# A change to a kernel

A Trainium2 kernel in raw Bass for eight cores. Each change is traced through the code before it is run; then its result is given, and at the end why.

## The inputs

From the reference program:

~~~python
D_MODEL = 1024
BATCH = 1
SEQ = 128
DEPTH = 1
DEC_BATCH = 1
DEC_SEQ = 1024
PAST_LEN = 128
GRID_W = 64
N_ATT_HEADS = 8
ATT_HEAD_DIM = 64
ATT_WIDTH = N_ATT_HEADS * ATT_HEAD_DIM
WIN_ROWS = 8
WIN_COLS = 16
N_ML_HEADS = 4
ML_HEAD_DIM = 128
ML_WIDTH = N_ML_HEADS * ML_HEAD_DIM
MIX_WIDTH = ATT_WIDTH + ML_WIDTH
N_GATES = 4 * N_ML_HEADS
PROJ_WIDTH = 3 * ATT_WIDTH + 4 * ML_WIDTH + N_GATES
ML_CHUNK = 64
D_FF = 2816
CONV_WIDTH = 3
ROPE_THETA = 10000.0
Q_BLOCK = 128
EPS = 1e-6
kernel_name = 'hybrid_natten_mlstm_prefix_dit_step'
_drawn_inputs = setup_inputs
def setup_inputs(seed: int = 0) -> dict:
    key = jax.random.key(seed)
    ks = jax.random.split(key, 26)
    f32 = jnp.float32
    def nrm(k, shape, s=1.0):
        return jax.random.normal(k, shape, f32) * s
    L = DEPTH
    i_bias = nrm(ks[0], (L, 2, 1, N_ML_HEADS), 0.1)
    f_bias = jnp.linspace(3.0, 6.0, N_ML_HEADS, dtype=f32) + nrm(ks[1], (L, 2, 1, N_ML_HEADS), 0.1)
    b_gate = jnp.concatenate([i_bias, f_bias], axis=2).reshape(L, N_GATES)
    return {
        'x_prompt': nrm(ks[2], (BATCH, SEQ, D_MODEL)),
        'x_sample': nrm(ks[3], (DEC_BATCH, DEC_SEQ, D_MODEL)),
        'cache_k': nrm(ks[4], (DEC_BATCH, L, PAST_LEN, N_ATT_HEADS, ATT_HEAD_DIM)),
        'cache_v': nrm(ks[5], (DEC_BATCH, L, PAST_LEN, N_ATT_HEADS, ATT_HEAD_DIM)),
        'state_C': nrm(ks[6], (DEC_BATCH, L, 2, N_ML_HEADS, ML_HEAD_DIM, ML_HEAD_DIM), 0.1),
        'state_n': nrm(ks[7], (DEC_BATCH, L, 2, N_ML_HEADS, ML_HEAD_DIM), 0.1),
        'state_m': nrm(ks[8], (DEC_BATCH, L, 2, N_ML_HEADS), 0.5),
        'c': nrm(ks[9], (DEC_BATCH, D_MODEL)),
        'c_ctx': nrm(ks[10], (D_MODEL,)),
        'w_mod': nrm(ks[11], (L, D_MODEL, 6 * D_MODEL), 0.5 * D_MODEL ** -0.5),
        'b_mod': nrm(ks[12], (L, 6 * D_MODEL), 0.02),
        'norm1_g': 1.0 + nrm(ks[13], (L, D_MODEL), 0.02),
        'norm2_g': 1.0 + nrm(ks[14], (L, D_MODEL), 0.02),
        'w_in': nrm(ks[15], (L, D_MODEL, PROJ_WIDTH), D_MODEL ** -0.5),
        'b_gate': b_gate,
        'q_norm_g': 1.0 + nrm(ks[16], (L, ATT_HEAD_DIM), 0.02),
        'k_norm_g': 1.0 + nrm(ks[17], (L, ATT_HEAD_DIM), 0.02),
        'rpb': nrm(ks[18], (L, N_ATT_HEADS, 2 * WIN_ROWS - 1, 2 * WIN_COLS - 1), 0.1),
        'ml_norm_g': 1.0 + nrm(ks[19], (L, ML_WIDTH), 0.02),
        'w_out': nrm(ks[20], (L, MIX_WIDTH, D_MODEL), MIX_WIDTH ** -0.5),
        'w_up': nrm(ks[21], (L, D_MODEL, 2 * D_FF), D_MODEL ** -0.5),
        'conv_w': nrm(ks[22], (L, CONV_WIDTH, 2 * D_FF), CONV_WIDTH ** -0.5),
        'conv_b': nrm(ks[23], (L, 2 * D_FF), 0.02),
        'w_down': nrm(ks[24], (L, D_FF, D_MODEL), D_FF ** -0.5),
    }
def setup_inputs(seed=0):
    import zlib
    import numpy as np
    out = dict(_drawn_inputs(seed))
    spreads = {}
    factors = {'cache_k': 4.542,
     'cache_v': 3.4,
     'state_C': 8.0,
     'state_n': 8.0,
     'state_m': 8.0,
     'norm2_g': 8.0,
     'q_norm_g': 8.0,
     'k_norm_g': 8.203,
     'rpb': 49.611,
     'ml_norm_g': 25.117,
     'conv_b': 8.0}
    for name, (base, spread) in spreads.items():
        noise = np.random.default_rng([zlib.crc32(name.encode()), seed]).standard_normal(out[name].shape)
        drawn = base * np.exp(spread * noise) if base else spread * noise
        out[name] = __import__('jax').numpy.asarray(drawn.astype(out[name].dtype))
    for name, factor in factors.items():
        out[name] = (out[name] * factor).astype(out[name].dtype)
    return out
~~~

## The kernel

This version passes the check below. Parts that the changes do not touch are left out, as marked.

~~~python
from contextlib import ExitStack
import concourse.bass as bass
from concourse import mybir
F32 = mybir.dt.float32
F32R = mybir.dt.float32r
ALU = mybir.AluOpType
ACT = mybir.ActivationFunctionType
AX = mybir.AxisListType
CORES = 8
P = 128
D = 1024
KT = D // P
CTX = 128
LAT = 1024
GRID_W = 64
GRID_H = LAT // GRID_W
WIN_ROWS, WIN_COLS = 8, 16
# ... lines 18 to 24 left out
FT = FF // P
EPS = 1e-6
NEG = -1e30
BLK = 512
# ... lines 29 to 33 left out
TOK = 8 * P
TT = TOK // P
# ... lines 36 to 42 left out
RB = 32
DIRS = ((0, 0), (1, RB))
FAR_RING = 4
SC1, SH1, G1, SC2, SH2, G2 = range(6)
# ... lines 47 to 53 stand in the diff
def stream_order():
    out, at = [], [0]
    def mod(*blocks):
        out.extend(("m", b, k) for k in range(KT) for b in blocks)
# ... lines 58 to 78 left out
STREAM = stream_order()
PLACE = {e: n for n, e in enumerate(STREAM)}
SPLITS = sum(1 for e in STREAM if e[0] == "w")
IN_AT = [GATE_N + IN_N * n for n in range(7)]
# ... lines 83 to 87 left out
    slot, before, last = [], [], {}
# ... lines 89 to 97 left out
def late_turn(i):
    return LATE_PAIRS.index(i - i % 2)
RAW_START = PLACE["m", 4, 0] // 2
RAW_END = (PLACE["w", OUT_AT + S_MIX] + R) // 2
RAW_PLACES = range(R // 2)
START_PLACES = range(R_END // 2, (R_END + R_START) // 2)
PAIR_SLOT, PAIR_BEFORE = pair_slots((len(STREAM) + 1) // 2, ((0, [*START_PLACES, *RAW_PLACES]), (RAW_START, RAW_PLACES), (RAW_END, range(R_END // 2))))
LATE_SLOT, LATE_BEFORE = pair_slots(len(LATE_PAIRS), ((0, range(S_MIX // 2)), (S_MIX // 2, range(S_END // 2))))
# ... lines 106 to 113 stand in the diff
    return sum(1 for j in range(i + 1) if which(j) == value)
class Links:
    def __init__(self, eng, sem):
        self.eng, self.sem, self.k = eng, sem, 0
# ... lines 118 to 121 left out
class Weights:
    def __init__(self, nc, ctx, io):
        self.io = io
        self.raw = ctx.enter_context(nc.sbuf_tensor("raw_slices", [P, R, BLK], F32))
        sem = lambda name: ctx.enter_context(nc.semaphore(name))
        self.raw_in = [sem(f"raw_in{j}") for j in range((R_END + R_START) // 2)]
        self.mod_used, self.mod_taken = sem("mod_used"), sem("mod_taken")
# ... lines 129 to 134 left out
    def early(self, nc, ctx):
        self.hi = ctx.enter_context(nc.sbuf_tensor("high_slices", [P, S, BLK], F32R))
        self.lo = ctx.enter_context(nc.sbuf_tensor("low_slices", [P, S, BLK], F32R))
# ... lines 138 to 143 left out
    def raw_at(self, place, n=1):
        at = 2 * PAIR_SLOT[place // 2] + place % 2
# ... lines 146 to 148 left out
        else:
            ring, at = (self.raw, at) if at < R else (self.raw_more, at - R)
        return ring[:, at:at + n, :] if n > 1 else ring[:, at, :]
    def late_pair(self, q):
        at = 2 * LATE_SLOT[q]
        (hi, lo), at = (self.late_parts[0], at) if at < S_MIX else (self.late_parts[1], at - S_MIX)
        return hi[:, at:at + 2, :], lo[:, at:at + 2, :]
    def parts(self, i, cols=slice(0, BLK)):
        if i < OUT_AT:
            return self.hi[:, i % S, cols], self.lo[:, i % S, cols]
        hi, lo = self.late_pair(late_turn(i))
        return hi[:, i % 2, cols], lo[:, i % 2, cols]
    def load(self, sp, until):
        while 2 * self.loaded < min(until, len(STREAM)):
            q = self.loaded
            before = PAIR_BEFORE[q]
            for e in [] if before is None else STREAM[2 * before:2 * before + 2]:
                if e[0] == "w" and whole(e[1]):
                    sp.wait_ge(self.released, e[1] + 1)
# ... lines 168 to 174 stand in the diff
            self.loaded += 1
    def wait_raw(self, eng, e):
        q = PLACE[e] // 2
        eng.wait_ge(self.raw_in[PAIR_SLOT[q]], 16 * PAIR_SLOT[:q + 1].count(PAIR_SLOT[q]))
        return self.raw_at(PLACE[e])
    def wait_low(self, eng, i):
        if i >= OUT_AT:
            eng.wait_ge(self.late_lo, late_turn(i) + 1)
        else:
            pool = early_on_pool(i)
            eng.wait_ge(self.lo_pool if pool else self.lo_dve, count(early_on_pool, i, pool))
    def act(self, act, slices):
        for i in slices:
            raw = self.wait_raw(act, ("w", i))
            if i >= S:
                act.wait_ge(self.released, i - S + 1)
            act.activation(self.parts(i)[0], raw, ACT.Copy).then_inc(self.hi_act, 1)
    def low(self, eng, i):
        eng.wait_ge(self.hi_act, i + 1)
        hi, lo = self.parts(i)
        return eng.tensor_tensor(lo, self.raw_at(PLACE["w", i]), hi.bitcast(F32), ALU.subtract)
# ... lines 196 to 203 left out
    def wait_late(self, eng, q):
        self.wait_raw(eng, ("w", LATE_PAIRS[q]))
        if LATE_BEFORE[q] is not None:
            eng.wait_ge(self.released, LATE_PAIRS[LATE_BEFORE[q]] + 2)
        return self.late_pair(q)[0], self.raw_at(PLACE["w", LATE_PAIRS[q]], 2)
    def late_act(self, act, pairs):
        for q in pairs:
            act.activation(*self.wait_late(act, q), ACT.Copy).then_inc(self.late_hi, 1)
    def late_low(self, eng, pairs):
        for q in pairs:
            eng.wait_ge(self.late_hi, q + 1)
            hi, lo = self.late_pair(q)
            eng.tensor_tensor(lo, self.raw_at(PLACE["w", LATE_PAIRS[q]], 2), hi.bitcast(F32), ALU.subtract).then_inc(self.late_lo, 1)
def pair(pe, out, a, b, first, last):
    n = out.shape[1] // 2
    low = lambda: pe.matmul(out[:, 0:n], a[1], b[:, 0, :], start=False, stop=False)
    if not first:
        low()
    mm = pe.matmul(out, a[0], b, start=first, stop=last)
    return low() if first else mm
def three(pe, out, a, b, first, last):
    pe.matmul(out, a[0], b[0], start=first, stop=False)
    pe.matmul(out, a[0], b[1], start=False, stop=False)
    return pe.matmul(out, a[1], b[0], start=False, stop=last)
def block_of(k):
    return range(IN_AT[k], IN_AT[k] + IN_N)
COLS = {}
for _name, _n in (("c", KT), ("b_mod", 6 * KT), ("gains", 2 * KT), ("b_gate", 1), ("qk_gain", 2), ("ml_gain", MH), ("m_init", 1),
                  ("flag", 1), ("edge", 1), ("conv_w", 3 * 2 * FT), ("conv_b", 2 * FT)):
    COLS[_name] = slice(sum(s.stop - s.start for s in COLS.values()), sum(s.stop - s.start for s in COLS.values()) + _n)
N_COLS = COLS["conv_b"].stop
MATS = {}
for _name, _n in (("ident", P), ("swap", P), ("pairs", P), ("cos_q", OWN), ("sin_q", OWN)):
    MATS[_name] = slice(sum(s.stop - s.start for s in MATS.values()), sum(s.stop - s.start for s in MATS.values()) + _n)
N_MATS = MATS["sin_q"].stop
def project(nc, io, keep, w, right):
    with ExitStack() as ctx, ExitStack() as far:
        def sb(name, shape, dt=F32):
            return ctx.enter_context(nc.sbuf_tensor(name, shape, dt))
        def ps(name, n):
            return ctx.enter_context(nc.psum_tensor(name, [P, n], F32))
        def sem(name):
            return ctx.enter_context(nc.semaphore(name))
        cols, mats, modc = keep["cols"], keep["mats"], keep["mod"]
        w.early(nc, ctx)
        space = right.enter_context(nc.sbuf_tensor("tokens", [P, TT * (MW + MH * HD)], F32, side="right"))
        xT = space[:, 0:KT * TOK].rearrange("p (k n) -> p k n", k=KT)
        keep["k_ml"] = k_ml = space[:, 0:TT * MW].rearrange("p (t n) -> p t n", t=TT)
        keep["v_ml"] = v_ml = space[:, TT * MW:].rearrange("p (t h n) -> p t h n", t=TT, h=MH)
        h_far = far.enter_context(nc.sbuf_tensor("pj_h_far", [P, KT, 2, FAR], F32R, side="right"))
        far.close()
        keep["kT"] = kT = right.enter_context(nc.sbuf_tensor("keysT", [P, HP, KEYS], F32, side="right"))
        keep["v_at"] = v_at = right.enter_context(nc.sbuf_tensor("values", [P, AT, AW], F32, side="right"))
# ... lines 257 to 269 left out
        lf, li, run, row_tmp = (scratch[0:RW, j * TOK:(j + 1) * TOK] for j in range(4))
        gain = sb("pj_gain", [P, KT])
        csilu = keep["csilu"]
        acc = [sb(f"pj_mod_acc{j}", [P, BLK]) for j in range(2)]
# ... lines 274 to 280 stand in the diff
        res = sb("pj_own_result", [RW, 3, OWN])
        nat = keep["qT"][0:RW, :, :, :].rearrange("p a h n -> p (a h n)")[:, 0:6 * P].rearrange("p (a n) -> p a n", a=3)
        tiny = sb("pj_tiny", [RW, 8])
        two = ps("pj_two", 2 * BLK)
        rows = ps("pj_rows", 2 * BLK)
        unit = [ps(f"pj_unit{j}", BLK) for j in range(3)]
        spare = ps("pj_spare", BLK)
# ... lines 288 to 298 left out
        far_summed = sem("pj_far_summed")
        far_rstd = sem("pj_far_rstd")
        far_scaled = sem("pj_far_scaled")
# ... lines 302 to 308 stand in the diff
        h_hi = sem("pj_h_hi")
        far_shifted = sem("pj_far_shifted")
        h_lo_near = sem("pj_h_lo_near")
# ... lines 312 to 341 left out
        act_link = sem("pj_act_link")
# ... lines 343 to 345 left out
        KV_BANKS = 5
        ones, ident = keep["ones"], mats[:, MATS["ident"]]
        def near_or_far(k, t):
            if t < NT:
                return [h_near[:, k, part, t * P:(t + 1) * P] for part in range(2)]
            return [h_far[:, k, part, t * P - NEAR:(t + 1) * P - NEAR] for part in range(2)]
        @block.sync
        def _(sp):
            def load_x(j, tokens, done):
                sp.dma_start(xT[:, 2 * j:2 * j + 2, tokens], io["xT"][:, 2 * j:2 * j + 2, tokens]).then_inc(done[j], 16)
            for j in range(4):
                load_x(j, slice(0, NEAR), near_in)
            w.load(sp, PLACE["m", 4, 0])
            for j in range(4):
                load_x(j, slice(NEAR, TOK), far_in)
            w.load(sp, PLACE["m", 10, 0] + R)
        @block.gpsimd
        def _(pool):
            link = Links(pool, pool_link)
            w.pool(pool, range(GATE_N + KT))
            pool.wait_ge(w.released, IN_AT[MK] + KT)
# ... lines 367 to 373 left out
        def wait_kv(eng, b, t):
            if t == TT - 1:
                eng.wait_ge(w.released, IN_AT[b] + KT)
            else:
                eng.wait_ge(kv_done, (TT - 1) * (b - MV) + t + 1)
# ... lines 379 to 386 stand in the diff
            a = [rows[:, 0:BLK], rows[:, BLK:], unit[0][:, :], spare[:, :]] if b == MO else [two[:, 0:BLK], two[:, BLK:], unit[1][:, :], unit[2][:, :]]
            return [x[:, 0:2 * OWN] for x in a]
        def rms_cuts():
            n = 2 * OWN
            return [(slice(0, n), unit[0][:, 0:n]), (slice(n, 2 * n), spare[:, 0:n])]
        def token_bank(t):
            return (rows[:, 0:BLK], rows[:, BLK:], two[:, BLK:])[t % 3]
        def wait_tile(eng, b, t, done):
            if t == NT - 1:
                eng.wait_ge(w.released, IN_AT[b] + KT)
            else:
# ... lines 398 to 421 stand in the diff
                pe.wait_ge(added, j + 1)
# ... lines 423 to 430 stand in the diff
                return three(pe, out, w.parts(i, at), (h[:, k, 0, tokens], h[:, k, 1, tokens]), first, last)
            def gates_near(ks):
                for k in ks:
                    if k % 4 == 0:
                        w.wait_low(pe, k // 4)
                    pe.wait_ge(h_lo_near, k + 1)
                    gate_product(rows[:, 0:BLK], slice(0, BLK), k, h_near, k == 0, k == KT - 1)
                    gate_product(rows[:, BLK:NEAR], slice(BLK, NEAR), k, h_near, k == 0, False)
            def gates_far():
                for k in range(KT):
                    pe.wait_ge(h_lo_far, k + 1)
                    mm = gate_product(rows[:, NEAR:TOK], slice(0, FAR), k, h_far, False, k == KT - 1)
                    if k % 4 == 3:
                        mm.then_inc(w.released, 1)
            def sum_far():
                pe.wait_ge(far_added, KT - 1)
                pe.wait_ge(mod_read, 4)
                pe.matmul(spare[:, P:P + FAR], ones[:, :], far_sum, start=True, stop=True).then_inc(far_summed, 1)
            def token_tile(b, t, bank, last, ks=range(KT)):
                for k in ks:
                    if t == 0:
                        w.wait_low(pe, IN_AT[b] + k)
                    mm = three(pe, bank, near_or_far(k, t), w.parts(IN_AT[b] + k), k == 0, k == KT - 1)
                    if last:
                        mm.then_inc(w.released, 1)
                return mm
            def kv_block(b, first=0, between=lambda t: None):
                for t in range(first, TT):
                    n = TT * (b - MV) + t
                    if n >= KV_BANKS:
                        pe.wait_ge(kv_read, n - KV_BANKS + 1)
                    mm = token_tile(b, t, kv_bank(n), t == TT - 1)
                    if t < TT - 1:
                        mm.then_inc(kv_done, 1)
                    between(t)
            def own_block(b):
                for k in range(KT):
                    w.wait_low(pe, IN_AT[b] + k)
                    for c, bank in enumerate(own_banks(b)):
                        at = slice(c * P, c * P + P)
                        mm = pair(pe, bank, w.parts(IN_AT[b] + k, at), h_near[:, k, :, 0:OWN], k == 0, k == KT - 1)
# ... lines 472 to 477 left out
            def ak_turn(t):
                pe.wait_ge(ak_scaled, t + 1)
                if t >= 2:
                    pe.wait_ge(ak_read, t - 1)
# ... lines 482 to 505 stand in the diff
                pe.wait_ge(weigh, 1)
                pe.wait_ge(own_rows, 1)
                for t in range(1, TT):
                    pe.transpose(rows[:, (t - 1) * RW:t * RW], run[:, t * P:(t + 1) * P], ident[0:RW, 0:RW])
                for t in range(2):
# ... lines 511 to 517 stand in the diff
                    turn_weights()
            kv_block(MK, 0, beside_keys)
            pe.wait_ge(kv_read, 2 * TT - 1)
            own_block(MQ)
            pe.wait_ge(kv_read, 2 * TT)
            pe.wait_ge(turned_read, 1)
            pe.wait_ge(mod_read, 8)
# ... lines 525 to 533 left out
            for t in range(NT):
                wait_bank(t)
                mm = token_tile(AK, t, token_bank(t), t == NT - 1)
# ... lines 537 to 546 left out
            for t in range(NT):
                wait_bank(NT + t)
                mm = token_tile(AV, t, token_bank(NT + t), t == NT - 1)
# ... lines 550 to 553 left out
                if t == 1:
                    mod_columns(8)
                if t == NT - 1:
                    mod_columns(9)
        @block.scalar
        def _(act):
# ... lines 560 to 562 left out
            act.activation(csilu[:, :], cols[:, COLS["c"]], ACT.Silu).then_inc(silu_c, 1)
            for k in range(KT):
                act.wait_ge(near_in[k // 2], 16)
                if k >= 2:
                    act.wait_ge(added, k // 2)
                act.activation(sq[k % 2], xT[:, k, 0:NEAR], ACT.Square).then_inc(squared, 1)
# ... lines 569 to 576 stand in the diff
                act.wait_ge(hi_done, k + 1)
                act.activation(xT[:, k, tokens], xT[:, k, tokens], ACT.Identity, **at).then_inc(done, 1)
            def near(k):
                act.wait_ge(scaled, k + 1)
                act.wait_ge(gained, k // (KT // 2) + 1)
                set_h(k, slice(0, NEAR), h_near, h_hi, h_set)
# ... lines 583 to 594 left out
            for to, name in ((mats[:, :], "mats"), (cos[:, :, :, :], "cos"), (sin[:, :, :, :], "sin"), (keep["pick"][:, :, :], "pick")):
# ... lines 596 to 608 left out
            link.wait(act.activation(rstd[:, NEAR:], spare[:, P:P + FAR], ACT.Ln, scale=1.0 / D, bias=keep["eps"][:, 0:1]))
            act.activation(rstd[:, NEAR:], rstd[:, NEAR:], ACT.Exp, scale=-0.5).then_inc(far_rstd, 1)
            for k in range(KT):
                act.wait_ge(far_scaled, k + 1)
                set_h(k, slice(NEAR, TOK), h_far, far_hi, far_shifted)
            for to, name in ((li, "mask_i"), (lf, "mask_f")):
                act.dma_start(to, io[name]).then_inc(small_in, 16)
            def take_v(t):
                n = t
                wait_kv(act, MV, t)
                act.wait_ge(ones_set, 2)
                act.activation(v_ml[:, t, :, 0:MD], kv_bank(n).rearrange("p (h n) -> p h n", h=MH), ACT.Copy).then_inc(kv_read, 1)
            def take_k(t):
                n = TT + t
# ... lines 623 to 625 left out
                act.activation(k_raw[t % 2], kv_bank(n), ACT.Copy, scale=MD ** -0.5).then_inc(kv_read, 1)
# ... lines 627 to 629 left out
            link.wait(act.activation(row_tmp, row_tmp, ACT.Exp, scale=-1.0))
# ... lines 631 to 633 left out
            for t in range(4, TT - 1):
                take_v(t)
            w.act(act, block_of(MK))
            take_v(TT - 1)
# ... lines 638 to 642 left out
            act.activation(keep["rows"][:, 0:OWN], nat[:, 1, 0:OWN], ACT.Copy, scale=-1.0).then_inc(own_exp, 1)
            act.activation(keep["rows"][:, OWN:2 * OWN], nat[:, 1, 0:OWN], ACT.Exp, scale=-1.0, bias=tiny[:, 4:5]).then_inc(own_exp, 1)
            act.activation(keep["rows"][:, 2 * OWN:3 * OWN], nat[:, 2, 0:OWN], ACT.Exp, scale=-1.0).then_inc(own_exp, 1)
            for t in range(TT - 1):
                take_k(t)
            w.act(act, block_of(MQ))
            take_k(TT - 1)
            w.act(act, block_of(MO))
            act.wait_ge(w.released, IN_AT[MQ] + KT)
            for c, bank in enumerate(own_banks(MQ)):
                act.activation(keep["q_ml"][:, c, :], bank[:, 0:OWN], ACT.Copy).then_inc(own_read, 1)
            w.act(act, block_of(AQ))
            act.wait_ge(w.released, IN_AT[MO] + KT)
            for c, bank in enumerate(own_banks(MO)):
                act.activation(keep["o_gate"][:, c, :], bank[:, 0:OWN], ACT.Copy).then_inc(own_read, 1)
            w.act(act, block_of(AK))
            act.wait_ge(w.released, IN_AT[AQ] + KT)
            act.wait_ge(k_rope, TT)
            for c, bank in enumerate(own_banks(AQ)):
                act.activation(q_raw[:, c * OWN:(c + 1) * OWN], bank[:, 0:OWN], ACT.Copy).then_inc(own_read, 1)
# ... lines 663 to 669 left out
            def take_ak(t):
                act.wait_ge(ak_turned, t + 1)
                act.activation(kT[:, :, t * P:(t + 1) * P], unit[1 + t % 2][:, :].rearrange("p (h n) -> p h n", h=HP), ACT.Identity,
                               scale=cols[:, COLS["qk_gain"]][:, 1:2]).then_inc(ak_read, 1)
            def take_av(t):
                wait_tile(act, AV, t, av_done)
                act.activation(v_at[:, t, :], token_bank(NT + t), ACT.Copy).then_inc(av_read, 1)
# ... lines 677 to 680 left out
            for at, bank in rms_cuts():
                op = act.activation(rms_r[:, at], bank, ACT.Ln, scale=1.0 / AD, bias=keep["eps"][:, 0:1])
            link.wait(op)
            act.activation(rms_r, rms_r, ACT.Exp, scale=-0.5).then_inc(rms_rstd, 1)
# ... lines 685 to 695 left out
        def _(dve):
# ... lines 697 to 699 left out
            dve.memset(ones[:, :], 1.0).then_inc(ones_set, 1)
            dve.memset(nat[:, :, :], 0.0)
            dve.memset(keep["qT"][AD:P, 0, :, :], 0.0)
            dve.wait_ge(silu_c, 1)
            def mod_block(b, ks=range(KT)):
# ... lines 705 to 711 stand in the diff
                        dve.tensor_scalar(to, raw, csilu[:, 0:1], None, ALU.mult).then_inc(w.mod_used, 1)
                    else:
                        dve.wait_ge(w.mod_used, turn * KT + k)
                        dve.scalar_tensor_tensor(out=to, in0=raw, scalar=csilu[:, k:k + 1], in1=to, op0=ALU.mult, op1=ALU.add).then_inc(w.mod_used, 1)
            for j in range(KT // 2):
                dve.wait_ge(squared, 2 * j + 2)
                if j >= 2:
# ... lines 719 to 725 stand in the diff
                dve.tensor_tensor(xT[:, k, 0:NEAR], xT[:, k, 0:NEAR], rstd[:, 0:NEAR], ALU.mult).then_inc(scaled, 1)
            def scale_far(k):
                dve.tensor_tensor(xT[:, k, NEAR:], xT[:, k, NEAR:], rstd[:, NEAR:], ALU.mult).then_inc(far_scaled, 1)
            def low_near(k):
                dve.wait_ge(h_set, k + 1)
                dve.tensor_tensor(h_near[:, k, 1, :], xT[:, k, 0:NEAR], h_near[:, k, 0, :].bitcast(F32), ALU.subtract).then_inc(h_lo_near, 1)
# ... lines 732 to 734 left out
            def add_far(ks):
                for k in ks:
# ... lines 737 to 740 left out
            def gain_of(part):
                mod_take(2 * part, 2 * part + 1)
                dve.wait_ge(mod_read, 2 * part + 2)
                at = slice(part * KT // 2, (part + 1) * KT // 2)
# ... lines 745 to 759 stand in the diff
            low_near(1)
            mod_block(2, range(1, 3))
            low_near(2)
            mod_block(2, range(3, 5))
# ... lines 764 to 770 stand in the diff
            low_near(5)
            add_far(range(4, 6))
# ... lines 773 to 779 stand in the diff
                scale_far(k)
                low_far(k - 1)
            low_far(KT - 1)
# ... lines 783 to 789 stand in the diff
            dve.scalar_tensor_tensor(out=li[:, :], in0=rows[0:RW, :], scalar=bias[0:RW], in1=li[:, :], op0=ALU.add, op1=ALU.add)
            link.wait(dve.tensor_scalar(run[:, :], rows[64:64 + RW, :], bias[64:64 + RW], None, ALU.add))
            dve.scalar_tensor_tensor(out=row_tmp, in0=run[:, :], scalar=-1.0, in1=run[:, :], op0=ALU.mult, op1=ALU.max).then_inc(soft_in, 1)
            mod_block(5, range(4))
# ... lines 794 to 821 left out
            mod_block(5, range(4, KT))
            def rope(t):
                dve.wait_ge(kv_read, TT + t + 1)
# ... lines 825 to 829 left out
                c = cos[:, t:t + 1, :, :].to_broadcast([P, MH, 2, 32])
# ... lines 831 to 841 left out
            mod_block(6)
# ... lines 843 to 845 left out
            dve.tensor_copy(keep["w_cols"][:, :, :], rows[:, 0:(TT + 1) * RW].rearrange("p (t r) -> p t r", r=RW)).then_inc(turned_read, 1)
            dve.memset(keep["qT"][0:AD, 1, :, :], 0.0)
            mod_take(5)
            mod_block(7)
# ... lines 850 to 856 left out
            def add_own(b, to):
                for c, bank in enumerate(own_banks(b)):
                    dve.wait_ge(own_read, (MQ, MO, AQ).index(b) * 4 + c + 1)
# ... lines 860 to 889 left out
            mod_block(8, range(4))
            sum_ak(1)
            scale_ak(1)
            mod_block(8, range(4, KT))
# ... lines 894 to 896 left out
            for b in range(2):
                at = slice(AD * b, AD * b + AD)
# ... lines 899 to 905 left out
            mod_block(9)
# ... lines 907 to 909 left out
def mix(nc, io, keep, w):
    with ExitStack() as ctx:
        def sb(name, shape, dt=F32):
            return ctx.enter_context(nc.sbuf_tensor(name, shape, dt))
        def sem(name):
            return ctx.enter_context(nc.semaphore(name))
        cols, mats, ones, pick = keep["cols"], keep["mats"], keep["ones"], keep["pick"]
# ... lines 917 to 925 left out
        kw = [sb(f"mx_kw{j}", [P, TT - 1, MD]) for j in range(2)]
# ... lines 927 to 936 left out
        acc = keep["mod_acc"] = [keep[name][:, :, :].rearrange("p h n -> p (h n)")[:, 0:BLK] for name in ("q_ml", "o_gate")]
# ... lines 938 to 960 left out
        both = sem("mx_both")
# ... lines 962 to 984 left out
        def row(n):
# ... lines 986 to 991 left out
        def _(sp):
            def load_bias(n):
                if n >= 3:
                    sp.wait_ge(biased, n - 2)
                for rows in (slice(0, QT // 16 * 16), slice(QT // 16 * 16, QT)):
                    sp.dma_start(bias[n % 3][rows, :], io["bias"][n][rows, :]).then_inc(bias_in[n % 3], 16)
            sp.dma_start(causal[:, :, :, :], io["causal"]).then_inc(causal_in, 16)
            sp.dma_start(state[:, :, :, :], io["start"]).then_inc(start_in, 16)
            for n in range(3):
                load_bias(n)
            sp.dma_start(io["new_k"], kT[:, :, 0:OWN]).then_inc(outs, 16)
            sp.dma_start(io["new_v"], v_at[:, 0:2, :]).then_inc(outs, 16)
            sp.dma_start(io["new_m"], keep["m_out"][:, :]).then_inc(outs, 16)
            ahead = PLACE["m", MOD_BLOCKS - 2, 0] + R
            w.load(sp, ahead // 2 * 2)
            sp.wait_ge(state_done, N)
            sp.dma_start(io["new_state"], state[:, :, :, :]).then_inc(outs, 16)
            for n in range(UNITS):
                if n + 3 < UNITS:
                    load_bias(n + 3)
                w.load(sp, (ahead + sum(m < n for m in MOD_AT)) // 2 * 2)
            w.load(sp, (ahead + 2 * KT) // 2 * 2)
            sp.wait_ge(outs, 64)
        @block.gpsimd
        def _(pool):
            for n in range(N):
                if n >= 2:
                    pool.wait_ge(upd_done, n - 1)
                h, r = n // 2, row(n)
                pool.tensor_tensor(kw[n % 2][:, :, :], k_ml[:, 1:TT, h * MD:(h + 1) * MD],
                                   w_cols[:, 0:TT - 1, r:r + 1].to_broadcast([P, TT - 1, MD]), ALU.mult).then_inc(kw_done, 1)
        @block.tensor
        def _(pe):
# ... lines 1025 to 1028 left out
            def update(n):
# ... lines 1030 to 1032 left out
                for t in range(1, TT):
                    mm = pe.matmul(one[n % 2][:, 0:HD], kw[n % 2][:, t - 1, :], v_ml[:, t, n // 2, :], start=(t == 1), stop=(t == TT - 1))
# ... lines 1035 to 1041 left out
            def read_out(n):
# ... lines 1043 to 1049 left out
                for part, (v, c) in enumerate((([v_ml[:, t, h, 0:MD] for t in range(2)], state[:, r, h, 0:MD]), ([ones[:, :]] * 2, n_rep[n % 2][:, :]))):
                    o = out[:, part * OWN:(part + 1) * OWN]
# ... lines 1052 to 1095 left out
            def head_sums(c):
# ... lines 1097 to 1099 left out
                pe.matmul(one[3][:, 0:2 * OWN], ones[:, :], hsq[:, 2 * c:2 * c + 2, :].rearrange("p h n -> p (h n)"), start=True, stop=True).then_inc(h_sum, 1)
# ... lines 1101 to 1126 left out
        def _(act):
            link = Links(act, act_link)
            def spread(n):
# ... lines 1130 to 1132 left out
                act.activation(bc[n % 3][:, :], bank(0, n, NR), ACT.Copy).then_inc(bc_read, 1)
# ... lines 1134 to 1136 left out
            def spread_n(n):
# ... lines 1138 to 1140 left out
                act.activation(n_rep[n % 2][:, :], ones[:, :], ACT.Identity, scale=state[:, n % 2, n // 2, MD:HD]).then_inc(n_done, 1)
            for t in range(2):
                act.wait_ge(turned, t + 1)
                act.activation(k_own[:, :, t, :], one[2 + t][:, :].rearrange("p (h n) -> p h n", h=MH), ACT.Copy).then_inc(turned_read, 1)
# ... lines 1145 to 1150 left out
            def exps(n):
                act.wait_ge(biased, n + 1)
                p = prob[n % 3][0:QT, :]
                act.activation(p, p, ACT.Exp, scale=-1.0, bias=low[0:QT, n:n + 1], accum_out=total[0:QT, n:n + 1]).then_inc(expd, 1)
            def take_probs(n):
# ... lines 1156 to 1158 left out
                act.activation(probT[n % 2], one[n % 2][:, 0:AT * QT].rearrange("p (t n) -> p t n", t=AT), ACT.Copy).then_inc(taken, 1)
            def take_head(n):
                act.wait_ge(summed, n + 1)
                act.wait_ge(inverted, n + 1)
                act.activation(heads[0:QT, n % 2, n // 2 * AD:(n // 2 + 1) * AD], one[2 + n % 2][0:QT, 0:AD], ACT.Identity, scale=total[0:QT, n:n + 1])\
                   .then_inc(heads_taken, 1)
            for n in range(UNITS + 4):
# ... lines 1166 to 1171 left out
                if n in PRE_TURNS:
                    w.late_act(act, [PRE_TURNS.index(n)])
# ... lines 1174 to 1176 left out
                if n == GATED - 2:
                    act.wait_ge(h_sum_read, 2)
                    link.wait(act.activation(den[:, 0, :, :], den[:, 0, :, :], ACT.Ln, scale=1.0 / MD, bias=keep["eps"][:, 0:1]))
                    act.activation(den[:, 0, :, :], den[:, 0, :, :], ACT.Exp, scale=-0.5).then_inc(h_rstd, 1)
                if n == GATED + 1:
                    act.wait_ge(h_out, 1)
                    act.activation(mixed[:, HP:, 0, :], num[:, 1, :, :], ACT.Copy).then_inc(ml_hi, 1)
        @block.vector
        def _(dve):
            link = Links(dve, vec_link)
            dve.wait_ge(causal_in, 16)
            def log_weights(n):
# ... lines 1189 to 1191 left out
                for t in range(2):
                    a = w_cols[:, TT - 1 + t, row(n):row(n) + 1]
# ... lines 1194 to 1234 left out
            def mod_slice(j):
                b, k = MOD_BLOCKS - 2 + j // KT, j % KT
                raw = w.wait_raw(dve, ("m", b, k))
                a = acc[j // KT]
                if j == KT:
                    dve.wait_ge(h_out, 1)
                if k == 0:
                    op = dve.tensor_scalar(a, raw, keep["csilu"][:, 0:1], None, ALU.mult)
                else:
                    dve.wait_ge(w.mod_used, mod_turn(b) * KT + k)
                    op = dve.scalar_tensor_tensor(out=a, in0=raw, scalar=keep["csilu"][:, k:k + 1], in1=a, op0=ALU.mult, op1=ALU.add)
                op.then_inc(w.mod_used, 1)
# ... lines 1247 to 1257 left out
            for n in range(UNITS + 4):
# ... lines 1259 to 1266 left out
                if n in MOD_AT:
                    mod_slice(MOD_AT.index(n))
                if n - 1 in PRE_TURNS:
                    w.late_low(dve, [PRE_TURNS.index(n - 1)])
# ... lines 1271 to 1284 left out
def finish(nc, io, keep, w):
    with w.more, ExitStack() as ctx:
        def sb(name, shape, dt=F32):
            return ctx.enter_context(nc.sbuf_tensor(name, shape, dt))
        def sem(name):
            return ctx.enter_context(nc.semaphore(name))
# ... lines 1291 to 1345 left out
        def _(sp):
            sp.dma_start(xo[:, :, :], io["x_own"]).then_inc(x_in, 16)
            w.load(sp, len(STREAM))
            for first, end in ((0, 4), (4, 7), (7, KT)):
                sp.wait_ge(y_done, end)
                sp.dma_start(io["y"][:, first:end, :], y[:, first:end, :]).then_inc(y_out, 16)
            sp.wait_ge(y_out, 48)
# ... lines 1353 to 1360 left out
        def _(pe):
            def rank(out, i, c, x, first, last):
                at = slice(c * P, c * P + P)
                return pair(pe, out[:, c, 0:2 * OWN], w.parts(i, at), x, first, last)
# ... lines 1365 to 1368 left out
            def by_columns(out, slices, xs, first, done):
                for c in range(4):
                    for n, i in enumerate(slices):
                        if c == 0:
                            w.wait_low(pe, i)
                        mm = rank(out, i, c, xs(n), first and n == 0, n == len(slices) - 1)
# ... lines 1375 to 1386 left out
            for k in range(KT):
                pe.wait_ge(squared, k + 1)
                mm = pe.matmul(banks[0][:, 0, 0:OWN], keep["ones"][:, :], sq[:, k, :], start=(k == 0), stop=(k == KT - 1))
            mm.then_inc(summed, 1)
            for j in range(KT):
                mm = pe.matmul(banks[1][:, 0, j:j + 1], keep["mod_acc"][j // 4][:, j % 4 * P:(j % 4 + 1) * P], keep["ones"][:, 0:1], start=True, stop=True)
            mm.then_inc(g2_out, 1)
            for b in range(U):
# ... lines 1395 to 1398 left out
                for k in range(KT):
# ... lines 1400 to 1402 left out
                    if whole(i):
                        raw = w.wait_raw(pe, ("w", i))
                        for c in range(4):
                            mm = pe.matmul(banks[b % 2][:, c, 0:OWN], raw[:, c * P:(c + 1) * P], h2_whole[:, WHOLE.index(k), :], start=False, stop=(k == KT - 1))
# ... lines 1407 to 1411 left out
            for d in range(2):
                pe.wait_ge(u_done, U - 1 + d)
                rest = FT - KT if d else FT
                for f in range(rest):
# ... lines 1416 to 1422 left out
            by_columns(banks[(U + 1) % 2], range(SPLITS - KT, SPLITS), lambda n: g[:, rest + n, :, :], False, y_cols)
        @block.scalar
        def _(act):
# ... lines 1426 to 1429 left out
            for half in range(2):
                act.wait_ge(heads_turned, half + 1)
                act.activation(mixed[:, 0:HP, 0, half * QT:(half + 1) * QT], turned_bank(half), ACT.Copy).then_inc(heads_hi, 1)
# ... lines 1433 to 1439 left out
            link.wait(act.activation(rstd[:, :], banks[0][:, 0, 0:OWN], ACT.Ln, scale=1.0 / D, bias=keep["eps"][:, 0:1]))
            act.activation(rstd[:, :], rstd[:, :], ACT.Exp, scale=-0.5).then_inc(rstd_done, 1)
            for k in range(KT):
# ... lines 1443 to 1445 left out
                if k in WHOLE:
                    act.activation(h2_whole[:, WHOLE.index(k), :], xn[:, k, :], ACT.Identity, bias=modc[:, m:m + 1]).then_inc(h2_set, 1)
            w.late_act(act, EARLY[6:])
            def take_lows(b):
# ... lines 1450 to 1452 left out
                act.activation(lows[b % 2][:, :, :], banks[b % 2][:, :, OWN:2 * OWN], ACT.Copy).then_inc(lows_read, 1)
            def centre(b):
# ... lines 1455 to 1457 left out
                for c in range(4):
# ... lines 1459 to 1461 left out
                    act.activation(conv[b % 2][:, c, :], u[b % 2][:, c, :], ACT.Identity, scale=cols[:, tap:tap + 1], bias=cols[:, off:off + 1])\
# ... lines 1463 to 1466 left out
            def high_g(b):
                act.wait_ge(g_done, b + 1)
                act.activation(g[:, 2 * b:2 * b + 2, 0, :], gx[b % 2][:, :, :], ACT.Copy).then_inc(g_hi, 1)
# ... lines 1470 to 1482 left out
        def _(dve):
            link = Links(dve, vec_link)
            def gated(out, tiles, acc, gate, done, x):
                for part in range(2):
                    for j in tiles:
                        m = mod_at(gate, j)
                        op = dve.scalar_tensor_tensor(out=out[:, j, :], in0=acc[:, j % 4, part * OWN:(part + 1) * OWN], scalar=modc[:, m:m + 1],
                                                      in1=(out if part else x)[:, j, :], op0=ALU.mult, op1=ALU.add)
                        if part:
                            op.then_inc(done, 1)
                    if not part:
                        link.wait(op)
            def gated_by_columns(out, acc, gate, done, x, cols_done, end, beside=lambda k: None):
                for c in range(4):
                    dve.wait_ge(*((cols_done, c + 1) if c < 3 else (w.released, end)))
                    gated(out, [4 + c], acc, gate, done, x)
# ... lines 1499 to 1501 left out
            for half in range(2):
                at = slice(half * QT, (half + 1) * QT)
# ... lines 1504 to 1513 left out
            def low_h2(k):
# ... lines 1515 to 1518 left out
                if k in WHOLE:
                    dve.wait_ge(h2_set, WHOLE.index(k) + 1)
                    pad = h2_whole[:, WHOLE.index(k), CTX_AT - 1:CTX_AT]
# ... lines 1522 to 1531 left out
            at = slice(G2 * KT, (G2 + 1) * KT)
# ... lines 1533 to 1572 left out
def token_lists(core):
# ... lines 1574 to 1576 left out
    lo, hi = LAT, 0
    for q in range(a, e):
# ... lines 1579 to 1581 left out
        lo, hi = min(lo, rs * GRID_W + cs), max(hi, (rs + WIN_ROWS - 1) * GRID_W + cs + WIN_COLS)
    lo, hi = min(lo, a), max(hi, e)
    assert hi - lo <= NEAR
    more = NEAR - (hi - lo)
    lo, more = lo - min(more, lo), more - min(more, lo)
    hi += more
    before, after = np.arange(a - 1, -1, -1), np.arange(e, LAT)
    nb, na = a - lo, hi - e
    return np.concatenate([np.arange(a, e), before[:nb], after[:na], before[nb:], after[na:]])
def core_constants(core):
# ... lines 1592 to 1594 left out
    cos, sin = np.ones((TOK, 2, 32), f), np.zeros((TOK, 2, 32), f)
    at = np.arange(TOK)
    if core < LATENT_CORES:
# ... lines 1598 to 1601 left out
        for g, p in enumerate((tokens // GRID_W, tokens % GRID_W)):
            ang = p.astype(f)[:, None] * freq[None, :]
            cos[:, g], sin[:, g] = np.cos(ang), np.sin(ang)
# ... lines 1605 to 1610 left out
    tile = lambda x: x.reshape(TT, P, 2, 32).transpose(1, 0, 2, 3)
# ... lines 1612 to 1635 left out
        at = np.nonzero((kr >= rs) & (kr < rs + WIN_ROWS) & (kc >= cs) & (kc < cs + WIN_COLS))
# ... lines 1637 to 1641 left out
def lay_out(inp):
# ... lines 1643 to 1648 left out
    part = lambda n: w_mod[:, n * D:(n + 1) * D]
# ... lines 1650 to 1656 left out
    for place, first in ((0, 0), (RB, 2 * MH), (64, MH), (64 + RB, 3 * MH)):
# ... lines 1658 to 1678 left out
    for core in range(CORES):
# ... lines 1680 to 1695 left out
def program(nc, io):
    with ExitStack() as ctx, ExitStack() as right:
        keep = {}
        def keeping(name, shape, dt=F32, to=ctx):
            keep[name] = to.enter_context(nc.sbuf_tensor("keep_" + name, shape, dt))
# ... lines 1701 to 1744 left out
~~~

## The check

Each version is built for the chip and then run in the instruction-level simulator with its race detector on. The run must end, and the outputs must be finite and agree with the reference within bounds. A version can fail by a data race, a semaphore race, a deadlock, NaN or inf, wrong values, a read of memory that it has not written, or a refusal by the build. The simulator fills memory that was never written with NaN and refuses most reads of bytes that still belong to an earlier tile. The race detector takes semaphore waits and drains, with what follows from them, as order. Queue order serves between TensorE's matmuls and transposes, except in the row-tile case below; on another engine it does not order a compute instruction's write after an earlier compute instruction's read, whatever the distance. It also counts as data races, when nothing orders them, two engines on one PSUM bank and 32-partition quadrant, reads included; two matmuls from different row tiles of one tiling mode into one bank and quadrant; and two Pool instructions in which different Q7 cores both read or both write the same 16 partitions, the cores being counted from each operand's start partition. A wait on an engine's compute instruction covers its earlier compute instructions. Most reads of SBUF or PSUM bytes last written under another tensor's name are refused, padding included.

## Change 1, to the kernel above

~~~diff
--- before.py
+++ after.py
@@ -47,7 +47,7 @@
 MOD_BLOCKS = 6 * D // BLK
 GATE_N, IN_N, UP_BLOCKS, DOWN_N = 2, KT, 2 * FF // BLK, FT
 MV, MK, MQ, MO, AQ, AK, AV = range(7)
-MOD_ON_TENSOR = (1,)
+MOD_ON_TENSOR = (0, 1, 3, 4)
 S, S_MIX, S_END = 10, 10, 14
 R, R_END, R_START = 12, 26, 12
 WHOLE = (KT - 2, KT - 1)
@@ -106,8 +106,9 @@
 def mod_at(part, k):
     return k // 4 * 2 * 4 + part * 4 + k % 4 if part in (SC1, SH1) else part * KT + k
 MOD_ON_VECTOR = [b for b in range(MOD_BLOCKS) if b not in MOD_ON_TENSOR]
+TENSOR_MODS = [e[1:] for e in STREAM if e[0] == "m" and e[1] in MOD_ON_TENSOR]
 def mod_turn(b):
-    return (MOD_ON_TENSOR if b in MOD_ON_TENSOR else MOD_ON_VECTOR).index(b)
+    return MOD_ON_VECTOR.index(b)
 def early_on_pool(i):
     return i % 2 == 1 and i < GATE_N + KT
 def count(which, i, value=True):
@@ -168,7 +169,7 @@
                 elif e[0] == "w":
                     self.wait_low(sp, e[1])
                 elif e[1] in MOD_ON_TENSOR:
-                    sp.wait_ge(self.mod_taken, mod_turn(e[1]) * KT + e[2] + 1)
+                    sp.wait_ge(self.mod_taken, TENSOR_MODS.index(e[1:]) + 1)
                 else:
                     sp.wait_ge(self.mod_used, mod_turn(e[1]) * KT + e[2] + 1)
             sp.dma_start(self.raw_at(2 * q, 2), self.io["stream"][:, 2 * q:2 * q + 2, :]).then_inc(self.raw_in[PAIR_SLOT[q]], 16)
@@ -274,7 +275,6 @@
         q_gain = sb("pj_q_gain", [P, 1])
         cos = sb("pj_cos", [P, TT, 2, 32])
         sin = sb("pj_sin", [P, TT, 2, 32])
-        mod_row_at = cos[0:1, :, :, :].rearrange("p t g f -> p (t g f)")
         half = sb("pj_half", [P, AH])
         ak_sum = sb("pj_ak_sum", [P, NT, AH])
         own = keep["q_ml"][0:RW, 0:2, :]
@@ -302,7 +302,6 @@
         far_hi = sem("pj_far_hi")
         gained = sem("pj_gained")
         h_set = sem("pj_h_set")
-        mod_row = sem("pj_mod_row")
         cols_done = sem("pj_cols_done")
         mod_read = sem("pj_mod_read")
         scaled = sem("pj_scaled")
@@ -379,8 +378,6 @@
         def mod_out(blocks):
             at = slice(4 * blocks[0], 4 * blocks[-1] + 4)
             return (spare if blocks[0] < 8 else two)[:, at], at
-        def mod_row_bank(b):
-            return unit[0][0:1, :]
         def kv_bank(n):
             return (unit[0][:, :], unit[1][:, :], unit[2][:, :], two[:, 0:BLK], two[:, BLK:])[n % KV_BANKS]
         def own_banks(b):
@@ -398,24 +395,21 @@
                 eng.wait_ge(done, t + 1)
         @block.tensor
         def _(pe):
-            def mod_slices(b, ks):
+            def mod_direct(blocks, ks=range(KT)):
                 for k in ks:
-                    raw = w.wait_raw(pe, ("m", b, k))
-                    pe.matmul(mod_row_bank(b), csilu[:, k:k + 1], raw, start=(k == 0), stop=(k == KT - 1)).then_inc(w.mod_taken, 1)
-            def mod_columns(*blocks):
-                if blocks[0]:
-                    pe.wait_ge(mod_read, blocks[0])
-                if blocks[-1] in MOD_ON_TENSOR:
-                    pe.wait_ge(mod_row, mod_turn(blocks[-1]) + 1)
-                for b in blocks:
-                    if b not in MOD_ON_TENSOR:
-                        pe.wait_ge(w.mod_used, (mod_turn(b) + 1) * KT)
-                    row = b in MOD_ON_TENSOR
-                    for j in range(4):
-                        at = slice(j * P, (j + 1) * P)
-                        part = mod_row_at[:, at] if row else acc[mod_turn(b) % 2][:, at]
-                        mm = pe.matmul(mod_out((b,))[0][:, j:j + 1], part, ones[0:1 if row else P, 0:1], start=True, stop=True)
-                    mm.then_inc(cols_done, 1)
+                    for b in blocks:
+                        raw = w.wait_raw(pe, ("m", b, k))
+                        for j in range(4):
+                            mm = pe.matmul(mod_out((b,))[0][:, j:j + 1], raw[:, j * P:(j + 1) * P], csilu[:, k:k + 1],
+                                           start=(k == 0 and j == 0 and b == blocks[0]), stop=(k == KT - 1 and j == 3 and b == blocks[-1]))
+                        mm.then_inc(w.mod_taken, 1)
+            def mod_columns(b):
+                pe.wait_ge(w.mod_used, (mod_turn(b) + 1) * KT)
+                pe.wait_ge(mod_read, b // 4 * 4 if b < 4 else b)
+                for j in range(4):
+                    part = acc[mod_turn(b) % 2][:, j * P:(j + 1) * P]
+                    mm = pe.matmul(mod_out((b,))[0][:, j:j + 1], part, ones[:, 0:1], start=True, stop=True)
+                mm.then_inc(cols_done, 1)
             pe.wait_ge(ones_set, 1)
             pe.wait_ge(silu_c, 1)
             for j in range(KT // 2):
@@ -423,8 +417,7 @@
                 for at in (slice(0, BLK), slice(BLK, NEAR)):
                     mm = pe.matmul(two[:, at], ones[:, :], sq_sum[j % 2][:, at], start=(j == 0), stop=(j == KT // 2 - 1))
                 mm.then_inc(summed, 1)
-            mod_slices(1, range(KT))
-            mod_columns(0, 1)
+            mod_direct((0, 1))
             def gate_product(out, tokens, k, h, first, last):
                 i = k // 4
                 at = slice(k % 4 * P, k % 4 * P + P)
@@ -482,24 +475,30 @@
                 for hp in range(HP):
                     mm = pe.transpose(unit[1 + t % 2][:, hp * P:(hp + 1) * P], ak_norm[t % 2][:, hp * P:(hp + 1) * P], ident)
                 mm.then_inc(ak_turned, 1)
-            first, rest = range(KT // 2), range(KT // 2, KT)
-            for k in first:
+            def v_chunk(k):
+                pe.wait_ge(h_hi, k + 1)
+                w.wait_low(pe, IN_AT[MV] + k)
+                hi, lo = w.parts(IN_AT[MV] + k)
+                for t in range(KV_BANKS):
+                    for part in (hi, lo):
+                        pe.matmul(kv_bank(t), near_or_far(k, t)[0], part, start=(k == 0 and part is hi), stop=False)
                 pe.wait_ge(h_lo_near, k + 1)
                 for t in range(KV_BANKS):
-                    token_tile(MV, t, kv_bank(t), False, [k])
-                if k < 2:
-                    gates_near([k])
-            mod_columns(2, 3)
-            gates_near([2, 3])
-            for k in rest:
-                pe.wait_ge(h_lo_near, k + 1)
-                for t in range(KV_BANKS):
-                    mm = token_tile(MV, t, kv_bank(t), False, [k])
+                    mm = pe.matmul(kv_bank(t), near_or_far(k, t)[1], hi, start=False, stop=(k == KT - 1))
                     if k == KT - 1:
                         mm.then_inc(kv_done, 1)
-                if k == KT // 2 + 1:
+            for k in range(KT // 2):
+                v_chunk(k)
+            gates_near([0, 1])
+            mod_direct((3,))
+            mod_columns(2)
+            gates_near([2, 3])
+            for k in range(KT // 2, KT):
+                v_chunk(k)
+                if k == KT - 2:
                     sum_far()
                 gates_near([k])
+            mod_direct((4,))
             gates_far()
             kv_block(MV, KV_BANKS)
             def turn_weights():
@@ -511,7 +510,7 @@
                     mm = pe.transpose(rows[:, (TT - 1 + t) * RW:(TT + t) * RW], nat[:, 0, t * P:(t + 1) * P], ident[0:RW, 0:RW])
                 mm.then_inc(turned, 1)
             def beside_keys(t):
-                for b, at in ((4, 1), (5, 4), (6, 5), (7, TT - 1)):
+                for b, at in ((5, 4), (6, 5), (7, TT - 1)):
                     if t == at:
                         mod_columns(b)
                 if t == 3:
@@ -569,8 +568,6 @@
             act.wait_ge(summed, KT // 2)
             link.wait(act.activation(rstd[:, 0:NEAR], two[:, 0:NEAR], ACT.Ln, scale=1.0 / D, bias=keep["eps"][:, 0:1]))
             act.activation(rstd[:, 0:NEAR], rstd[:, 0:NEAR], ACT.Exp, scale=-0.5).then_inc(rstd_done, 1)
-            act.wait_ge(w.mod_taken, KT)
-            act.activation(mod_row_at, mod_row_bank(1), ACT.Copy).then_inc(mod_row, 1)
             def set_h(k, tokens, hi, hi_done, done):
                 at = dict(scale=gain[:, k:k + 1], bias=modc[:, mod_at(SH1, k):mod_at(SH1, k) + 1])
                 act.activation(hi[:, k, 0, :], xT[:, k, tokens], ACT.Identity, **at).then_inc(hi_done, 1)
@@ -705,7 +702,7 @@
                 turn = mod_turn(b)
                 to = acc[turn % 2][:, :]
                 if turn >= 2 and ks[0] == 0:
-                    dve.wait_ge(cols_done, MOD_ON_VECTOR[turn - 2] + 1)
+                    dve.wait_ge(cols_done, turn - 1)
                 for k in ks:
                     raw = w.wait_raw(dve, ("m", b, k))
                     if k == 0:
@@ -719,7 +716,11 @@
                     dve.wait_ge(summed, j - 1)
                 dve.tensor_tensor(sq_sum[j % 2], sq[0], sq[1], ALU.add).then_inc(added, 1)
             def mod_take(*blocks):
-                dve.wait_ge(cols_done, blocks[-1] + 1)
+                for b in blocks:
+                    if b in MOD_ON_TENSOR:
+                        dve.wait_ge(w.mod_taken, TENSOR_MODS.index((b, KT - 1)) + 1)
+                    else:
+                        dve.wait_ge(cols_done, mod_turn(b) + 1)
                 bank, at = mod_out(blocks)
                 dve.tensor_tensor(modc[:, at], bank, cols[:, COLS["b_mod"]][:, at], ALU.add).then_inc(mod_read, len(blocks))
             def scale(k):
@@ -745,15 +746,11 @@
                 sc1 = mod_at(SC1, at.start)
                 dve.scalar_tensor_tensor(out=gain[:, at], in0=modc[:, sc1:sc1 + KT // 2], scalar=1.0, in1=cols[:, COLS["gains"]][:, at],
                                          op0=ALU.add, op1=ALU.mult).then_inc(gained, 1)
-            mod_block(0, range(3))
             dve.wait_ge(rstd_done, 1)
-            for k in range(3, KT):
-                scale(k - 3)
-                mod_block(0, [k])
-            for k in range(KT - 3, KT):
+            for k in range(KT):
                 scale(k)
+            gain_of(0)
             w.dve(dve, range(3))
-            gain_of(0)
             low_near(0)
             w.dve(dve, range(3, 6))
             mod_block(2, range(1))
@@ -764,7 +761,6 @@
             low_near(3)
             mod_block(2, range(5, KT))
             w.dve(dve, range(GATE_N + KT // 2, GATE_N + KT))
-            mod_block(3)
             gain_of(1)
             low_near(4)
             add_far(range(1, 4))
@@ -773,7 +769,6 @@
             low_near(6)
             add_far(range(6, KT))
             low_near(7)
-            mod_block(4, range(4))
             dve.wait_ge(far_rstd, 1)
             scale_far(0)
             for k in range(1, KT):
@@ -783,7 +778,6 @@
             dve.wait_ge(h_lo_near, KT)
             dve.wait_ge(h_lo_far, KT)
             dve.memset(v_ml[:, :, :, MD:HD], 1.0).then_inc(ones_set, 1)
-            mod_block(4, range(4, KT))
             dve.wait_ge(small_in, SMALL)
             dve.wait_ge(w.released, GATE_N)
             bias = cols[:, COLS["b_gate"]]
~~~

### Trace

1. The hunks, in order.
 - `MOD_ON_TENSOR` becomes (0, 1, 3, 4). `TENSOR_MODS` is new, and `mod_turn` counts vector blocks only.
 - `load` waits on `mod_taken` by place in `TENSOR_MODS`.
 - `mod_row_at`, `mod_row` and `mod_row_bank` go.
 - `mod_direct` writes `spare` columns straight from raw slices. `mod_columns` takes one block, with a new `mod_read` threshold.
 - `mod_direct((0, 1))` follows the near sums.
 - `v_chunk` is new. `mod_direct((3,))`, `mod_columns(2)`, `sum_far` (now at k=6) and `mod_direct((4,))` are placed anew.
 - `beside_keys` loses block 4.
 - ACT loses the row copy.
 - DVE: the `cols_done` threshold becomes `turn - 1`, `mod_take` waits per block, and `mod_block` of 0, 3 and 4 goes.

2. Counts. `MOD_ON_VECTOR` is [2, 5, 6, 7, 8, 9, 10, 11]. `mod_columns` runs 2, 5, 6, 7, 8, 9, so `cols_done` 1 means block 2, matching `mod_turn(b) + 1`. Block 6 (turn 2) reuses `acc[0]` after `cols_done` 1, and block 7 after 2. These agree.
 - The stream writes k outer and b inner, so `TENSOR_MODS` starts (0,0), (1,0), (0,1). `mod_direct((0, 1))` increments in that order, reaching 16. Block 3 ends at 24 and block 4 at 32 if the stream places 3 before 4. `mod_used` still counts in vector order, with block 2 ending at 8.

3. Does the shared bank spoil the sums of blocks 0 and 1? Only k=0, j=0, b=0 has `start`; it clears the bank's bits. The other seven columns find clear bits and overwrite at k=0, then add for k=1..7. The Trainium skill's PSUM page names this idiom: `first_mm` on the first matmul only, with disjoint columns. Blocks 3 and 4 clear bits again, but no earlier group is still accumulating, and a clear leaves data alone. The sums hold. The operands are legal: a raw 128-column F32 stationary, a one-column F32 moving operand, and PSUM output.

4. `v_chunk(0)`: five banks, each with hi×hi under `start`, then hi×lo, then the low part of h times hi; `stop` falls at k=7. `h_hi` k+1 covers the high half and `h_lo_near` k+1 the low half. `two` was read by ACT's near `Ln`; `h_hi` 1 comes from ACT afterwards, so its banks are free. `unit[0]` no longer carries the row. Nothing is read before it is written here.

5. Does `mod_direct((3,))` strike `spare` while DVE reads blocks 0 and 1? It has no `mod_read` wait. It follows `v_chunk(3)`, which waited `h_hi` 4. ACT's `near(k)` waits `gained`, and `gained` follows `mod_take(0, 1)` on DVE. That read is done. `mod_columns(2)` waits `mod_read` ≥ 0, closed by the same chain. The next DVE read, `mod_take(2, 3)`, waits `mod_taken` 24 and `cols_done` 1. `v_chunk(4)` then needs `gained` 2, and `sum_far` waits `mod_read` 4.

6. Could the new order lock up? PE's `mod_direct((3,))` needs raw slices of block 3, while MV chunks 0..3 must come first. The old DVE consumed block 3 after lowering its own share of the MV slices, up to the last pair, so MV loads cannot have waited on block 3's slots. `mod_columns(2)` needs `mod_used` 8, and DVE's `mod_block(2, range(5, KT))` needs only `low_near(3)` and raw slices before it. `gain_of(1)` then follows. No cycle shows.

7. `mod_direct((4,))` stands after `gates_near([7])` and before `gates_far()`. It writes `spare` columns 16..19 on all four quadrants. Its only wait is `wait_raw`. Who else uses that bank then? `sum_far` at k=6 wrote `spare[:, P:P + FAR]` and raised `far_summed`. ACT then reads it: `link.wait(act.activation(rstd[:, NEAR:], spare[:, P:P + FAR], ACT.Ln, ...))`. Is that read ordered before block 4's first matmul?
 - `h_hi` 8, waited on in `v_chunk(7)`: `near(7)` is on ACT's queue. From the `Ln` on, the printed ACT code has the `Exp`, the far loop, masks and takes, with no call of `near` among them, so `near(7)` precedes the `Ln`. Waiting on it says nothing of the `Ln`.
 - `h_lo_near` 8: DVE's `low_near(7)` comes before `dve.wait_ge(far_rstd, 1)`, so it does not carry the `Ln` either.
 - `raw_in` for ("m", 4, 0): SP's `load` waits on lows and on mod counters. The old DVE ran `mod_block(4, range(4))` before waiting `far_rstd`, so slice 0 cannot need DVE work from after that wait, such as an MK low. The MV and gate lows have already been waited on by PE. None of these is raised after the `Ln`.
 - `mod_taken` and `csilu` give no edge from the `Ln`.

8. In the old order block 4's columns were written in `beside_keys` at t=1, after `gates_far`, whose `h_lo_far` waits follow `far_scaled` and so `far_rstd`. That covered the `Ln`. The move to before `gates_far` drops this edge. The columns are disjoint (16..19 against 128 on), but the PSUM page guards by bank × quadrant, and a PE write against a ScalarE read of one bank collides whatever the columns. TensorE queue order covers `sum_far` against `mod_direct`, not ACT's read. So the pair is unordered.

9. Other places. `mod_columns(5)` waits `mod_read` 5, raised by block 4's `mod_take`, which is not among the printed lines; the old call had the same threshold. DVE's removed `mod_block` calls also removed their raw reads, and `silu_c` is still awaited. `scale(k)` still follows `rstd_done`. Whether any left-out ACT line waits on `cols_done` by an old number is not visible.

10. Forecast: most of the rearrangement is closed by `h_hi`, `gained` and `mod_read`. The exposed place is PE's first matmul of block 4 into `spare` beside ACT's far `Ln` of the same bank, with no path from one to the other. The race detector should report it as a PSUM bank conflict.

Verdict before the run: it fails with a data race (chance of passing: 7 in 100).

### Result

The version failed with a data race.

~~~text
PsumBankConflict: PSUM bank conflict (core 0): PE WRITE(pj_spare) and the earlier Activation READ(pj_spare) both use PSUM bank 7, partitions 0-31, and nothing orders them: the earlier instruction is Activation instruction #51 and engine PE is only synchronized with Activation instructions through #50.
Prior Instruction I-1675 : ACT Activation wait:S[pj_far_summed]>=1 out=[dt.float32@pj_scratch_set+3200:[[4096, 128], [1, 384]]] in=[dt.float32@pj_spare_set+128:[[512, 128], [1, 384]], dt.float32@keep_eps_set:[[1, 128], [1, 1]], 0.0009765625, 0] func=ActivationFunctionType.Ln  update:S[pj_act_link]++1
Current Instruction I-645 :  PE Matmult wait:S[raw_in0]>=48 out=[dt.float32@pj_spare_set+16:[[512, 128], [1, 1]]] in=[dt.float32@keep_csilu_set:[[8, 128], [1, 1]], dt.float32@raw_slices_set:[[6144, 128], [1, 128]]] start_tensor_calc=True stop_tensor_calc=False tile_size=(128, 128) tile_position=(0, 0) 
~~~

## Trying a fix

Step 7 found it: I-645 is the first matmul of `mod_direct((4,))`, writing `pj_spare` column 16; I-1675, Activation #51, is the far `Ln`, and PE knows ACT only through #50. PE needs an edge from after that read; `far_rstd`, raised by the following `Exp`, supplies it.

~~~diff
--- before.py
+++ after.py
@@ -499,4 +499,5 @@
                     sum_far()
                 gates_near([k])
+            pe.wait_ge(far_rstd, 1)
             mod_direct((4,))
             gates_far()
~~~

The `Exp` follows the `Ln` on ACT, so `far_rstd` 1 covers the read before PE writes block 4. The wait should not lock up: PE raised `far_summed` at k=6 and already covers ACT through #50, just before the `Ln`. No count or space changes. The remaining risk is a second fault in left-out lines, such as an old `cols_done` threshold, or memory of early raw slices reused after DVE's reads but not PE's. Chance of passing: 77 in 100.

The patched version passed the check.

The run confirms that `pe.wait_ge(far_rstd, 1)` closes the conflict on bank 7 and that neither doubt of the forecast, a stale `cols_done` count or reuse of raw slices, fails the check; the patched version was not run on a chip. It cures the fault and keeps the whole change. Block 4's matmuls now stand behind ACT's far `Ln` and `Exp`; the products of `gates_far()` already did, through their `h_lo_far` waits.

## Why change 1 failed

The deciding rule is that two engines on one PSUM bank and quadrant need an order even on disjoint columns; it comes from the Trainium skill's PSUM page and the check. Before the change, the `h_lo_far` waits in `gates_far()` gave it. A chip is exposed too: by that page an overlapping PE write and ScalarE read raise `PSUM_COLLISION`, and the reader mostly gets wrong data. Whether the two would overlap in time was not run.

The trace in hindsight. The forecast was right. Steps 7 and 8 decided it and hold: they name the bank, the far `Ln` and the missing edge. Recounted: the order of `TENSOR_MODS` gives 16, 24 and 32, provided block 3 comes before block 4, and block 4's columns are 16 to 19. Step 2's stream order rested on left-out lines of `stream_order`, and the raw-slot argument in step 6 on DVE's old order and on the old kernel having passed; step 9's `mod_read` 5 rested on an unprinted `mod_take`. The patched version adds only the one wait to the failing one, so its run settles the doubts of steps 6 and 9 for the simulator: no deadlock, and no stale `cols_done` wait that fails the check.

To carry over. When a PSUM write is moved earlier on TensorE, list the waits it used to stand behind and check that each other engine's read or write of that bank and 32-partition quadrant, at any columns, is still ordered against it.
